# A change to a kernel

A Trainium2 kernel in raw Bass. Each change is traced through the code before it is run; then its result is given, and at the end why.

## The inputs

From the reference program:

~~~python
D_MODEL = 1024
BATCH = 1
SEQ = 1024
DEPTH = 1
MEM_LEN = 256
MLA_HEADS = 8
MLA_NOPE = 64
MLA_ROPE = 32
MLA_V = 64
MLA_Q_RANK = 256
MLA_KV_RANK = 128
FOX_HEADS = 8
FOX_HEAD_DIM = 64
MIX_WIDTH = MLA_HEADS * MLA_V + FOX_HEADS * FOX_HEAD_DIM
IN_COLS = MLA_Q_RANK + MLA_KV_RANK + MLA_ROPE + 3 * FOX_HEADS * FOX_HEAD_DIM + FOX_HEADS
X_HEADS = 4
X_HEAD_DIM = D_MODEL // X_HEADS
N_EXPERTS = 32
TOP_K = 4
D_EXPERT = D_MODEL
SWIGLU_LIMIT = 7.0
SWIGLU_ALPHA = 1.702
ROPE_THETA = 10000.0
Q_BLOCK = 128
EPS = 1e-6
kernel_name = "hymba_mla_fox_memxattn_moe"
_drawn_inputs = setup_inputs
def setup_inputs(seed: int = 0) -> dict:
    key = jax.random.key(seed)
    ks = jax.random.split(key, 32)
    f32 = jnp.float32
    L = DEPTH
    nrm = lambda k, shape, fan_in: jax.random.normal(k, shape, f32) * (fan_in ** -0.5)
    gain = lambda k, shape: 1.0 + 0.02 * jax.random.normal(k, shape, f32)
    small = lambda k, shape: 0.01 * jax.random.normal(k, shape, f32)
    return {
        "x": jax.random.normal(ks[0], (BATCH, SEQ, D_MODEL), f32),
        "mem": jax.random.normal(ks[1], (BATCH, MEM_LEN, D_MODEL), f32),
        "ln_mix": gain(ks[2], (L, D_MODEL)),
        "w_in": nrm(ks[3], (L, D_MODEL, IN_COLS), D_MODEL),
        "q_norm": gain(ks[4], (L, MLA_Q_RANK)),
        "w_q_up": nrm(ks[5], (L, MLA_Q_RANK, MLA_HEADS * (MLA_NOPE + MLA_ROPE)), MLA_Q_RANK),
        "kv_norm": gain(ks[6], (L, MLA_KV_RANK)),
        "w_kv_up": nrm(ks[7], (L, MLA_KV_RANK, MLA_HEADS * (MLA_NOPE + MLA_V)), MLA_KV_RANK),
        "b_forget": jax.random.uniform(ks[8], (L, FOX_HEADS), f32, minval=1.0, maxval=4.0),
        "g_out_mla": gain(ks[9], (L, MLA_HEADS * MLA_V)),
        "g_out_fox": gain(ks[10], (L, FOX_HEADS * FOX_HEAD_DIM)),
        "w_o": nrm(ks[11], (L, MIX_WIDTH, D_MODEL), MIX_WIDTH),
        "ln_cross": gain(ks[12], (L, D_MODEL)),
        "mem_norm": gain(ks[13], (L, D_MODEL)),
        "w_xq": nrm(ks[14], (L, D_MODEL, D_MODEL), D_MODEL),
        "w_mem_kv": nrm(ks[15], (L, D_MODEL, 2 * D_MODEL), D_MODEL),
        "w_xo": nrm(ks[16], (L, D_MODEL, D_MODEL), D_MODEL),
        "ln_ffn": gain(ks[17], (L, D_MODEL)),
        "w_router": nrm(ks[18], (L, D_MODEL, N_EXPERTS), D_MODEL),
        "b_router": small(ks[19], (L, N_EXPERTS)),
        "w_gate_up": nrm(ks[20], (L, N_EXPERTS, D_MODEL, 2 * D_EXPERT), D_MODEL),
        "b_gate_up": small(ks[21], (L, N_EXPERTS, 2 * D_EXPERT)),
        "w_down": nrm(ks[22], (L, N_EXPERTS, D_EXPERT, D_MODEL), D_EXPERT),
        "b_down": small(ks[23], (L, N_EXPERTS, D_MODEL)),
        "ln_final": gain(ks[24], (D_MODEL,)),
    }
def setup_inputs(seed=0):
    import zlib
    import numpy as np
    out = dict(_drawn_inputs(seed))
    spreads = {}
    factors = {'ln_cross': 5.987,
     'mem_norm': 4.406,
     'b_gate_up': 39.974,
     'b_down': 45.84,
     'ln_final': 8.115,
     'ln_ffn': 5.517,
     'b_router': 6.986}
    for name, (base, spread) in spreads.items():
        noise = np.random.default_rng([zlib.crc32(name.encode()), seed]).standard_normal(out[name].shape)
        drawn = base * np.exp(spread * noise) if base else spread * noise
        out[name] = __import__('jax').numpy.asarray(drawn.astype(out[name].dtype))
    for name, factor in factors.items():
        out[name] = (out[name] * factor).astype(out[name].dtype)
    return out
~~~

## The kernel

This version passes the check below. Parts that the changes do not touch are left out, as marked.

~~~python
from contextlib import ExitStack
import concourse.bass as bass
import numpy as np
from concourse import mybir
F32 = mybir.dt.float32
BF16 = mybir.dt.bfloat16
I32 = mybir.dt.int32
U32 = mybir.dt.uint32
ALU = mybir.AluOpType
ACT = mybir.ActivationFunctionType
AX = mybir.AxisListType.X
P = 128
# ... lines 13 to 16 left out
        self.full = sem(name + "_full")
        self.free = sem(name + "_free")
        self.base = 0
    def after(self, fills):
        later = object.__new__(Handoff)
        later.full, later.free, later.base = self.full, self.free, self.base + fills
        return later
def shapes(x, mem, w_q_up, w_router, w_in):
    class S:
        pass
    S.T, S.D = x.shape[1:]
    S.NT, S.KD = S.T // P, S.D // P
    S.M = mem.shape[1]
    S.MT = S.M // P
    S.QR, S.KR, S.RO = 256, 128, 32
    S.H, S.DN, S.DV = 8, 64, 64
    S.DQ = S.DN + S.RO
    S.FW = S.H * S.DV
    S.LAT = S.QR + S.KR + S.RO + S.H
    S.IN = S.LAT + 3 * S.FW
    S.XH, S.XD = 4, S.D // 4
    S.E = w_router.shape[-1]
    S.TOP = 4
    S.CAP = 256
    S.MORE = S.T * S.TOP // (S.CAP + 1)
    S.ITEMS = S.E + S.MORE
    S.CLASSES = 6
    return S
def build(nc, S, a, out):
    T, D, NT, KD, H, FW, E, CAP = S.T, S.D, S.NT, S.KD, S.H, S.FW, S.E, S.CAP
    ctx = ExitStack()
    with ctx:
        def sem(name):
            return ctx.enter_context(nc.semaphore(name))
        base = (nc.sbuf_base + 63) // 64 * 64
# ... lines 52 to 98 left out
        more = keep("more", [P, 4, E])
# ... lines 100 to 116 left out
        v_mla = r("v_mla", [P, NT, FW])
        v_fox = r("v_fox", [P, NT, FW])
        r = Region(134, 207)
        w_in = r("w_in", [P, KD, S.IN])
        w_qu = r("w_qu", [P, 2, H * S.DQ])
# ... lines 122 to 126 left out
        lat = r("lat", [P, S.LAT])
# ... lines 128 to 139 left out
        q_sb = r("q_sb", [P, H, S.DQ])
        rot = r("rot", [P, 2, H, S.RO])
        krot = r("krot", [P, 2, S.RO])
        st_q = [r(f"st_q{g}", [S.DQ, 4, P]) for g in range(2)]
# ... lines 144 to 168 left out
        q_mla, k_mla = r("q_mla", [S.DQ, 2, T]), r("k_mla", [S.DQ, 2, T])
# ... lines 170 to 175 left out
        mix_out = [[r(f"mix_out{n}_{s}", [P, S.MT, MIX]) for s in range(2)]
# ... lines 177 to 229 left out
        glu = [r(f"glu{b}", [P, CAP]) for b in range(2)]
        lin = [r(f"lin{b}", [P, CAP]) for b in range(2)]
        sig = [r(f"sig{b}", [P, CAP]) for b in range(2)]
        ix = r("ix", [P, 2, 2])
        ixs = r("ixs", [P, 4])
        ixp = r("ixp", [P, 4])
        gidx = r("gidx", [P, 2], I32)
        sidx = r("sidx", [P, 4], I32)
        share = r("share", [P, 2])
        ov = r("ov", [P, 8, NQ])
        h_out = Region(15, 47)("h_out", [P, NT, D])
        last_rows = Region(59, 63)("last_rows", [P, D])
        g_fin = r("g_fin", [P, D])
        expert_b = r("expert_b", [BP, E], BF16)
        this_b = r("this_b", [BP, P], BF16)
        b_fp = nc.alloc_sbuf_tensor_at("b_fp", [BP, D], F32, offset=base + 71 * 1024)
        b_mid = nc.alloc_sbuf_tensor_at("b_mid", [BP, D], BF16, offset=base + 75 * 1024)
        b_thrice = nc.alloc_sbuf_tensor_at("b_thrice", [P, KD, BP], F32, offset=base + 75 * 1024)
        sum_f = r("sum_f", [P, NT])
        rstd_f = r("rstd_f", [P, NT])
        sum_l, rstd_l = r("sum_l", [P, 2]), r("rstd_l", [P, 2])
        def scratch(name, shape, dt=F32):
            return nc.dram_tensor(name, shape, dt, kind="Internal").ap()
        d_q = scratch("d_q", [H, S.DQ, T])
        d_k = scratch("d_k", [H, S.DQ, T])
        d_fq = scratch("d_fq", [FW, T])
        d_fk = scratch("d_fk", [FW, T])
        d_cneg = scratch("d_cneg", [H, T])
        d_rr = scratch("d_rr", [2, 2, T])
        d_vw = scratch("d_vw", [S.XH * S.M, D])
        d_xn = scratch("d_xn", [T, D])
        d_sum = scratch("d_sum", [T, D])
        d_gate = scratch("d_gate", [T * E, 1])
        bank = [ctx.enter_context(nc.psum_tensor(f"bank{b}", [P, 512], F32)) for b in range(4)]
        wide = [ctx.enter_context(nc.psum_tensor(f"wide{b}", [P, 1024], F32)) for b in range(2)]
        pt = bank[0:2]
        pp = bank[2:4]
        def bank_u(g):
            return wide[0][:, g * 512:(g + 1) * 512]
# ... lines 269 to 283 stand in the diff
        B_TILES = [6, 0, 7, 1, 5, 2, 4, 3]
        assert sorted(B_TILES) == list(range(NT))
        B_PAIRS = [(y, i) for y in range(2) for i in B_TILES]
        B_ROWS = (NT, NP - 1)
        B_MIX = [(NT + 2 * (n // S.MT), n // S.MT, n % S.MT) for n in range(S.XH * S.MT)]
        assert S.XH * S.MT * P == S.XH * S.M and B_MIX[-1][0] < NP - 1
        B_VALUES = [1 if p < NT - 1 and p % 2 or p == NP - 1 else 0 for p in range(NP)]
        B_PO = [B_VALUES.count(0), B_VALUES.count(1) + S.XH]
        def b_values_use(p):
            b = B_VALUES[p]
            return b, B_VALUES[:p + 1].count(b) + (S.XH if p == NP - 1 else 0)
        def b_mix_use(hd):
            return B_VALUES[:NT].count(1) + hd + 1
        def b_groups():
            used, at_, plan, rows_ = [0, 0], 0, [], []
            def take():
                nonlocal at_
                b = at_ % 2
                at_ += 1
                used[b] += 1
                return b, used[b]
            for p, (_, i) in enumerate(B_PAIRS):
                plan.append([[take() for _ in range(i // 4 + 1)] for _ in range(2)])
                if p in B_ROWS:
                    rows_.append(take())
            return plan, rows_, used
        def b_next(h, p, last):
            if p + 1 < NP:
                return h, p + 1
            return None if last else (h + 1, 0)
        def b_turn_first(p, nxt):
            return nxt is not None and p >= NT and B_PAIRS[nxt[1]][0] == 1 and B_PAIRS[p][1] >= 4
        def b_loop(eng, body):
            with eng.Fori(0, HP - 1) as h:
                body(h, False)
            body(HP - 1, True)
        B_PLAN, B_PLAN_ROWS, B_PT = b_groups()
        assert B_PT[0] == B_PT[1]
        ld = {n: sem("ld_" + n) for n in (
# ... lines 323 to 338 left out
        a_pt = [m_pt[b].after(S.MT * KD // 8) for b in range(2)]
        a_pp = [m_pp[b].after((KD // 2 + S.MT * D // 512) // 2) for b in range(2)]
        b_pt = [a_pt[b].after(A_PT[b] * NT) for b in range(2)]
        b_po = [a_pp[b].after(2 * NT) for b in range(2)]
# ... lines 343 to 402 left out
        def x_use(kinds, kind, i):
            places = [x for x in x_order if x[0] in kinds]
            if isinstance(i, int):
# ... lines 406 to 409 left out
        def x_pt_use(b, kind, i):
            use = x_use("TPR", kind, i)
            return x_pt[b].base + (0 if isinstance(use, int) and use == 1 else use)
# ... lines 413 to 420 left out
        def further_blocks(eng, body, at_first, at_last, some=None):
            some = any_further(eng) if some is None else some
# ... lines 423 to 459 left out
        def _(sp):
# ... lines 461 to 464 left out
            load(const[:, :], a["const"], ld["small"])
            load(gains[:, :], a["gains"], ld["small"])
            for g in range(KD // 2):
                load(w_mem_k[:, :, g * 2 * P:(g + 1) * 2 * P],
                     rows(a["w_mem_kv"][0])[:, :, g * 2 * P:(g + 1) * 2 * P], mem_k_in[g])
            load(w_mem_v[:, :, :], rows(a["w_mem_kv"][0])[:, :, D:2 * D], ld["w_mem_v"])
            load(bf_row[:, :], a["b_forget"][0].partition_broadcast(P), ld["swapped"])
            load(br_row[:, :], a["b_router"][0].partition_broadcast(P), ld["swapped"])
            for c in range(2):
                for g in range(2):
                    load(swapped[g * S.DN:(g + 1) * S.DN, c, :],
                         a["const"][(1 - g) * S.DN:(2 - g) * S.DN, 2 * c * P:(2 * c + 1) * P], ld["swapped"])
            w = rows(a["w_in"][0])
            cut = S.LAT - H
            load(w_in[:, :, 0:cut], w[:, :, 0:cut], ld["w_in"])
            load(w_in[:, :, cut:S.LAT], w[:, :, S.IN - H:S.IN], ld["w_in"])
            load(w_in[:, :, S.LAT:S.IN], w[:, :, cut:S.IN - H], ld["w_in"])
            load(w_qu[:, :, :], rows(a["w_q_up"][0]), ld["w_in"])
            for c in range(2):
                load(w_ku[:, c * H * S.DN:(c + 1) * H * S.DN].rearrange("p (h d) -> p h d", h=H),
                     a["w_kv_up"][0].rearrange("p (h c d) -> p c h d", h=H, c=2)[:, c, :, :], ld["w_in"])
            load(x_sb[:, :], a["x"][0, 0:P, :], a_x.full)
            barrier(sp, 1)
            load(cos[:, :, :], a["cos"].rearrange("(t p) c -> p t c", p=P), ld["rope"])
            load(sin[:, :, :], a["sin"].rearrange("(t p) c -> p t c", p=P), ld["rope"])
            def load_x(i):
                sp.wait_ge(a_x.free, 2 * i)
                load(x_sb[:, :], a["x"][0, bass.ds(i * P, P), :], a_x.full)
            def store_qk(i):
                now = bass.ds(i * P, P)
                for g, dst in ((FQ, d_fq), (FK, d_fk)):
                    sp.wait_ge(a_st[g].full, i + 1)
                    sp.dma_start(dst[:, now].rearrange("(c p) t -> p c t", p=P),
                                 st_f[g - FQ][:, :, :]).then_inc(a_st[g].free, 16)
                sp.wait_ge(a_st[KR_].full, i + 1)
                sp.dma_start(d_k[:, S.DN:, now].rearrange("h d t -> d h t"),
                             st_kr[:, :].unsqueeze(1).to_broadcast([S.RO, H, P])).then_inc(a_st[KR_].free, 16)
                sp.wait_ge(a_st[KN].full, i + 1)
# ... lines 503 to 509 stand in the diff
                sp.wait_ge(a_st[CNEG].full, i + 1)
                sp.dma_start(d_cneg[:, now], cneg_sb[:, :]).then_inc(a_st[CNEG].free, 16)
            with sp.Fori(0, NT - 1) as i:
                load_x(i + 1)
                store_qk(i)
            def first_heads(c0, c1, s):
                for dst, src in ((q_mla, d_q), (k_mla, d_k)):
                    load(dst[:, :, c0:c1], src[0:2, :, c0:c1].rearrange("h d t -> d h t"), s)
            for g in (Q0, KN, KR_):
                sp.wait_ge(a_st[g].free, a_st_free(g, NT - 1))
            sp.wait_ge(b_in[0].free, 1)
            first_heads(0, T - P, b_in[0].full)
            store_qk(NT - 1)
            for g in (Q0, KN, KR_):
                sp.wait_ge(a_st[g].free, a_st_free(g, NT))
            first_heads(T - P, T, ld["last_heads"])
            for g in range(7):
                sp.wait_ge(a_st[g].free, a_st_free(g, NT))
            barrier(sp, 2)
            def load_mla(h):
                sp.wait_ge(b_in[0].free, h + 1)
                for dst, src in ((q_mla, d_q), (k_mla, d_k)):
                    load(dst[:, :, :], src[bass.ds(h * 2, 2), :, :].rearrange("h d t -> d h t"), b_in[0].full)
            def mix_load(h, last=False):
                if last:
                    sp.wait_ge(b_v, 2 * HP - 1)
                load(mix_w[last][:, :, :], rows(a["w_xo"][0])[:, :, bass.ds(h * MIX, MIX)], mix_in)
            def mix_store(h, hd, last=False):
                s = hd % 2
                sp.wait_ge(mix_full, mix_full_done + S.XH * h + hd + 1)
                sp.dma_start(d_vw[hd * S.M:(hd + 1) * S.M, bass.ds(h * MIX, MIX)].rearrange("(u m) n -> m u n", u=S.MT),
                             mix_out[last][s][:, :, :]).then_inc(mix_free[s], 16)
            def load_fox(h):
                sp.wait_ge(b_in[1].free, h + 1)
                for dst, src in ((q_fox, d_fq), (k_fox, d_fk)):
                    load(dst[:, :], src[bass.ds(h * P, P), :], b_in[1].full)
                sp.wait_ge(b_cneg.free, h + 1)
                for a_ in range(2):
# ... lines 548 to 644 left out
        def _(po):
# ... lines 646 to 725 left out
            power(rstd[:, CN:CN + 2 * NT], sums[:, CN:CN + 2 * NT], FW, 2 * NT).then_inc(c_rstd, 1)
# ... lines 727 to 836 left out
                    bounds_check=T - 1, oob_is_err=False).then_inc(e_y.free, 16)
                po.wait_ge(e_y.free, 32 * E)
                po.sem_inc(e_left, 1)
            def po_further(i):
                gather(i + 1)
                shares(i)
                scatter(i)
            further_blocks(po, po_further, put_last_rows, lambda: norm_factors(len(F_TILES) + 1),
                           further)
        @block.scalar
        def _(ac):
            for t in range(S.MT):
                ac.wait_ge(mem_in[t], 16)
                ac.activation(mem_n[:, t, :], mem_sb[:, t, :], ACT.Square, accum_out=mem_ss[:, t:t + 1])
                ac.drain().then_inc(m_ss, 1)
            for t in range(S.MT):
                ac.wait_ge(m_rs, t + 1)
                ac.activation(mem_n[:, t, :], mem_sb[:, t, :], ACT.Copy, scale=mem_ss[:, 2 + t:3 + t]).then_inc(m_n, 1)
            ac.wait_ge(a_x.full, 16)
            ac.activation(wide[1][:, :], x_sb[:, :], ACT.Square, accum_out=mem_ss[:, 4:5])
            ac.drain().then_inc(a_ss, 1)
            ac.wait_ge(a_rstd, 1)
            ac.activation(x_sb[:, :], x_sb[:, :], ACT.Copy, scale=mem_ss[:, 5:6])
            ac.drain().then_inc(a_scaled, 1)
            ac.sem_inc(a_x.free, 1)
            barrier(ac, 1)
            for g in range(7):
                ac.sem_inc(a_st[g].free, A_STORES[g])
            for hd in (a_pc, *a_pu, *b_in, b_cneg, *b_s):
                ac.sem_inc(hd.free, 1)
            def a_pre(i):
                ac.wait_ge(a_x.full, 16 * (i + 1))
                ac.activation(sq_a[:, :], x_sb[:, :], ACT.Square, accum_out=st_a[:, 0:1])
                ac.drain().then_inc(a_ss, 1)
                ac.sem_inc(a_x.free, 1)
            def x_scaled(i):
                ac.wait_ge(a_rstd, i + 1)
                apart(ac)
                ac.activation(x_sb[:, :], x_sb[:, :], ACT.Copy, scale=rstd_a[:, bass.ds(i, 1)])
# ... lines 876 to 882 stand in the diff
                                  ACT.Copy).then_inc(a_pt[b].free, 1)
                    ac.drain().then_inc(a_st[g].full, 1)
            def a_main(i, more):
                ac.wait_ge(a_fz, i + 1)
                ac.activation(sq_a[:, 0:S.QR], lat[:, 0:S.QR], ACT.Square, accum_out=st_a[:, 2:3])
                ac.activation(sq_a[:, S.QR:S.QR + S.KR], lat[:, S.QR:S.QR + S.KR], ACT.Square,
                              accum_out=st_a[:, 3:4])
                ac.drain().then_inc(a_lss, 1)
                ac.activation(fz[:, 2, :], fz[:, 1, :], ACT.Exp)
                ac.drain()
                ac.activation(fz[:, 3, :], fz[:, 2, :], ACT.Ln, bias=1.0).then_inc(a_fl, 1)
                ac.wait_ge(a_pp[1].full, a_pp[1].base + 2 * i + 1)
                ac.wait_ge(a_st[FQ].free, a_st_free(FQ, i))
                ac.activation(st_f[0].rearrange("p c t -> p (c t)"), pp[1][:, :], ACT.Copy, scale=-SCALE[1])\
                    .then_inc(a_pp[1].free, 1)
                ac.drain().then_inc(a_st[FQ].full, 1)
                ac.wait_ge(a_pp[0].full, a_pp[0].base + 2 * i + 2)
                ac.wait_ge(a_st[FK].free, a_st_free(FK, i))
                ac.activation(st_f[1].rearrange("p c t -> p (c t)"), pp[0][:, :], ACT.Copy)\
                    .then_inc(a_pp[0].free, 1)
                ac.drain().then_inc(a_st[FK].full, 1)
                if more:
                    a_pre(i + 1)
                hq = H // 2
                for g in range(2):
                    ac.wait_ge(a_pu[g].full, 2 * i + 1)
                    ac.activation(q_sb[:, hq * g:hq * (g + 1), :],
                                  bank_u(g)[:, 0:hq * S.DQ].rearrange("p (h c) -> p h c", h=hq),
                                  ACT.Copy, scale=-SCALE[0]).then_inc(a_pu[g].free, 1)
                ac.drain().then_inc(a_up, 1)
                ac.wait_ge(a_pu[0].full, 2 * i + 2)
                ac.wait_ge(a_st[KN].free, a_st_free(KN, i))
                ac.activation(st_kn.rearrange("p c t -> p (c t)"), bank_u(0), ACT.Copy).then_inc(a_pu[0].free, 1)
                ac.drain().then_inc(a_st[KN].full, 1)
                ac.wait_ge(a_pu[1].full, 2 * i + 2)
                ac.activation(v_mla[:, bass.ds(i, 1), :].rearrange("p o c -> p (o c)"), bank_u(1), ACT.Copy)\
# ... lines 919 to 928 stand in the diff
            arrive(ac)
            def b_exp(h, p, a_, first=False):
                y, i = B_PAIRS[p]
                L = P * (i + 1)
                ac.wait_ge(b_low, 2 * NP * h + 2 * p + a_ + 1)
                ph, pb = (h, p - 1) if p else (h - 1, NP - 1)
                if not first and B_PAIRS[pb][1] < 4:
                    b, k = B_PLAN[pb][a_][-1]
                    ac.wait_ge(b_pt[b].full, b_pt[b].base + B_PT[b] * ph + k)
                n = y * NP + a_ * NT + i
                e = ac.activation(prob[a_][:, 0:L], (wide, biased)[y][a_][:, 0:L], ACT.Exp, bias=low[:, n:n + 1], scale=-1.0,
                                  accum_out=rs[:, n:n + 1])
                if y == 0:
                    e.then_inc(b_s[a_].free, 1)
                ac.drain().then_inc(b_p[a_], 1)
            def b_second(h, p, a_):
                y, i = B_PAIRS[p]
                if i >= 4:
                    b, k = B_PLAN[p][a_][1]
                    ac.wait_ge(b_pt[b].full, b_pt[b].base + B_PT[b] * h + k)
                    ac.activation(prob_t[0][a_][:, 4:i + 1, :].rearrange("p k t -> p (k t)"), pt[b][:, 0:(i - 3) * P],
                                  ACT.Copy).then_inc(b_pt[b].free, 1)
                    ac.drain().then_inc(b_pta, 1)
            def b_out(h, p):
                (y, i), (b, use) = B_PAIRS[p], b_values_use(p)
                ac.wait_ge(b_po[b].full, b_po[b].base + B_PO[b] * h + use)
                apart(ac)
                ac.activation(o_t[:, bass.ds(h + y * HP, 1), i * P:(i + 1) * P].rearrange("p o t -> p (o t)"), pp[b][:, 0:P],
                              ACT.Copy).then_inc(b_po[b].free, 1)
                ac.drain().then_inc(b_ot, 1)
            def mix_evict(h, hd, last):
                s = hd % 2
                if last and hd == 0:
                    ac.wait_ge(b_v, 2 * HP)
                ac.wait_ge(mix_free[s], mix_free_done[s] + 16 * (S.XH // 2 * h + hd // 2 + 1))
                ac.wait_ge(b_po[1].full, b_po[1].base + B_PO[1] * h + b_mix_use(hd))
                ac.activation(mix_out[last][s][:, :, :].rearrange("p u n -> p (u n)"), pp[1][:, :], ACT.Copy)\
                    .then_inc(b_po[1].free, 1)
                ac.drain().then_inc(mix_full, 1)
# ... lines 968 to 1014 left out
            def x_body(i, before, more=True):
# ... lines 1016 to 1023 left out
                if more:
                    x_queries(i + 1)
                if before is not None:
                    x_square(before)
                if before is not None:
                    r_rows(before)
# ... lines 1030 to 1074 left out
            def step(i, e, before, first=False, last=False):
                for m in range(KD):
                    ac.wait_ge(e_glu, KD * i + m + 1)
                    ac.activation(sig[m % 2][:, :], glu[m % 2][:, :], ACT.Sigmoid, scale=1.702).then_inc(e_sig, 1)
                    if m == 1 and before is not None:
                        rows_back(before)
# ... lines 1081 to 1118 left out
        def _(pe):
# ... lines 1120 to 1140 left out
            pe.wait_ge(m_ss, S.MT + n)
            n = 0
            for g in range(KD // 2):
                b = n % 2
                pe.wait_ge(mem_k_in[g], 16)
                pe.wait_ge(m_pp[b].free, n // 2 + 1)
                for j in range(2):
                    c = 2 * g + j
                    m = product(pp[b][:, j * S.M:(j + 1) * S.M],
                                [(w_mem_k[:, k, c * P:(c + 1) * P], mem_t[:, k, :]) for k in range(KD)])
                m.then_inc(m_pp[b].full, 1)
                n += 1
            pe.wait_ge(ld["w_mem_v"], 16)
            for g in range(KD // 2):
                b = n % 2
                pe.wait_ge(m_pp[b].free, n // 2 + 1)
                for j in range(2):
                    c = 2 * g + j
                    m = product(pp[b][:, j * S.M:(j + 1) * S.M],
                                [(w_mem_v[:, k, c * P:(c + 1) * P], mem_t[:, k, :]) for k in range(KD)])
                m.then_inc(m_pp[b].full, 1)
                n += 1
            def turn(use, b, srcs):
                pe.wait_ge(a_pt[b].free, use)
                return transposes(pt[b], srcs, ident).then_inc(a_pt[b].full, 1)
            def x_in(i):
                pe.wait_ge(a_scaled, i + 1)
                for b in range(2):
                    turn(a_in_use(b, i), b, [x_sb[:, j * P:(j + 1) * P] for j in range(4 * b, 4 * b + 4)])
            def project(i, b, k, c0, c1, between={}):
                pe.wait_ge(a_pp[b].free, a_pp[b].base + 2 * i + k)
                for kk in range(KD):
                    m = pe.matmul(pp[b][:, 0:c1 - c0], xt[:, kk, :], w_in[:, kk, c0:c1], start=kk == 0, stop=kk == KD - 1)
                    if kk in between:
                        between[kk]()
                m.then_inc(a_pp[b].full, 1)
            def features(i, b, k, c0):
                pe.wait_ge(a_pp[b].free, a_pp[b].base + 2 * i + k)
                for c in range(FW // P):
# ... lines 1180 to 1189 stand in the diff
                features(i, 1, 1, S.LAT)
                pe.wait_ge(a_latn, i + 1)
                turn(a_pt[0].base + A_PT[0] * i + 2, 0, [*(latn[:, j, :] for j in range(3)), kr_rows[:, :]])
                features(i, 0, 2, S.LAT + FW)
                pe.wait_ge(a_latt, i + 1)
                hq = H // 2
                for g in range(2):
                    pe.wait_ge(a_pu[g].free, 2 * i + 1)
                    w = hq * S.DQ
                    product(bank_u(g)[:, 0:w], [(lat_t[:, kk, :], w_qu[:, kk, g * w:(g + 1) * w]) for kk in range(2)])\
                        .then_inc(a_pu[g].full, 1)
                def keys_up():
                    pe.wait_ge(a_pu[0].free, 2 * i + 2)
                    for c in range(H // 2):
                        m = product(bank_u(0)[:, c * P:(c + 1) * P], [(w_ku[:, c * P:(c + 1) * P], lat_t[:, 2, :])])
# ... lines 1205 to 1216 stand in the diff
            pe.wait_ge(ld["w_in"], 96)
            with pe.Fori(0, NT - 1) as i:
                a_tile(i, True)
            a_tile(NT - 1, False)
            arrive(pe)
            for g in range(2):
                pe.wait_ge(a_pu[g].free, 2 * NT + 1)
            pe.wait_ge(a_pc.free, NT + 1)
            def scores(h, p, a_):
                i = B_PAIRS[p][1]
                L = P * (i + 1)
                if p == 0 and a_ == 0:
                    pe.wait_ge(b_in[0].full, 32 * (h + 1))
                if i == NT - 1:
                    pe.wait_ge(ld["last_heads"], 32)
                pe.wait_ge(b_s[a_].free, NP * h + p + 1)
                for c in range(0, L, 512):
                    w = min(512, L - c)
                    pe.matmul(wide[a_][:, c:c + w], q_mla[:, a_, i * P:(i + 1) * P], k_mla[:, a_, c:c + w], start=True,
                              stop=c + w < L)
                pe.matmul(wide[a_][:, L - P:L], ident_b[:, :], mask_b[:, :], start=False, stop=True)\
                    .then_inc(b_s[a_].full, 1)
            def scores_pair(h, p):
                i = B_PAIRS[p][1]
                L = P * (i + 1)
                if p == NT:
                    pe.wait_ge(b_in[1].full, 32 * (h + 1))
                for a_ in range(2):
                    pe.wait_ge(b_s[a_].free, NP * h + p + 1)
                half = [slice(a_ * S.DN, (a_ + 1) * S.DN) for a_ in range(2)]
                for c in range(0, L, 512):
                    w = min(512, L - c)
                    for a_ in range(2):
                        pe.matmul(wide[a_][:, c:c + w], q_fox[half[a_], i * P:(i + 1) * P], k_fox[half[a_], c:c + w],
                                  start=True, stop=c + w < L)
                for idn, tri_mask, stop in ((ident_b, mask_b, False), (ident_x, mask_x, True)):
                    for a_ in range(2):
                        m = pe.matmul(wide[a_][:, L - P:L], idn[half[a_], :], tri_mask[half[a_], :], start=False, stop=stop)
                        if stop:
# ... lines 1256 to 1268 left out
            long_upto = [2 * sum(i >= 4 for _, i in B_PAIRS[:p + 1]) for p in range(NP)]
# ... lines 1270 to 1293 left out
            def b_body(h, last):
                for p in range(NP):
                    y = B_PAIRS[p][0]
                    nxt = b_next(h, p, last)
                    pair = nxt is not None and B_PAIRS[nxt[1]][0] == 1
# ... lines 1299 to 1334 left out
            def x_turn(i, kind):
                last = kind == "R" and isinstance(i, int) and i == NT - 1
# ... lines 1337 to 1360 left out
            def x_out(i, done=None):
                pe.wait_ge(x_pxt, i + 1)
                for g in range(2):
                    if g == 1 and done is not None:
# ... lines 1365 to 1382 left out
            def x_body(i, before, done, ahead=2):
# ... lines 1384 to 1394 left out
                if before is not None:
                    x_out(before, done)
# ... lines 1397 to 1401 left out
                if done is not None:
# ... lines 1403 to 1429 left out
            def if_second(n, yes, no):
                if n is None:
# ... lines 1432 to 1527 left out
            def whole(i, before, w, n_before, later, look_ahead=None):
# ... lines 1529 to 1531 left out
                if before is not None:
                    if_second(n_before, lambda: e_turn_out(before, (0, 1)), nothing)
                e_gate_up(i, 2, 3, w)
                if before is not None:
                    if_second(n_before, lambda: e_turn_out(before, (2, 3)), no_second_rows)
# ... lines 1537 to 1545 left out
                if look_ahead is not None:
# ... lines 1547 to 1587 left out
                        else:
                            up_to(end, w, level - 1)
            for c, w in enumerate(reversed(WIDTHS)):
                up_to(below[c], w, LEVELS)
            assert S.T * S.TOP <= E * P
            def pe_further(i):
                whole(i, None, CAP, None, None)
                e_turn_out(i, beyond=True)
            further_blocks(pe, pe_further, nothing, nothing)
        @block.vector
        def _(ve):
            def scaled(dst, src, g, k, w):
                return ve.tensor_tensor(dst, src.rearrange("p (k t) -> p k t", k=k),
                                        g.unsqueeze(2).to_broadcast([P, k, w]), ALU.mult)
            for hd in (*m_pt, *m_pp):
                ve.sem_inc(hd.free, 1)
            ve.wait_ge(ld["small"], 32)
            n = 0
            for t in range(S.MT):
                for g in range(KD // 4):
                    b = n % 2
                    ve.wait_ge(m_pt[b].full, n // 2 + 1)
                    scaled(mem_t[:, 4 * g:4 * g + 4, t * P:(t + 1) * P], pt[b][:, :], g_mem[:, 4 * g:4 * g + 4], 4, P)\
                        .then_inc(m_pt[b].free, 1)
                    ve.drain().then_inc(m_ss, 1)
                    n += 1
            n = 0
            for g in range(KD // 2):
                b = n % 2
                ve.wait_ge(m_pp[b].full, n // 2 + 1)
                ve.tensor_copy(km[:, 2 * g:2 * g + 2, :].rearrange("p k t -> p (k t)"), pp[b][:, :])\
                    .then_inc(m_pp[b].free, 1)
                n += 1
            for g in range(KD // 2):
                b = n % 2
                ve.wait_ge(m_pp[b].full, n // 2 + 1)
                ve.tensor_copy(vm_t[:, 2 * g:2 * g + 2, :].rearrange("p k t -> p (k t)"), pp[b][:, :])\
                    .then_inc(m_pp[b].free, 1)
                n += 1
# ... lines 1627 to 1635 stand in the diff
                ve.sem_inc(a_x.free, 1)
            def a_tile(i, more):
                ve.wait_ge(a_pp[0].full, a_pp[0].base + 2 * i + 1)
                ve.tensor_copy(lat[:, :], pp[0][:, 0:S.LAT]).then_inc(a_pp[0].free, 1)
                ve.drain()
                ve.tensor_tensor(fz[:, 0, :], lat[:, S.LAT - H:S.LAT], bf_row[:, :], ALU.add)
                ve.drain()
                ve.tensor_scalar(fz[:, 4, :], fz[:, 0, :], -1.0, None, ALU.mult)
                ve.drain()
                ve.tensor_tensor(fz[:, 1, :], fz[:, 0, :], fz[:, 4, :], ALU.min)
                ve.drain().then_inc(a_fz, 1)
                ci = cos[:, bass.ds(i, 1), :]
                si = sin[:, bass.ds(i, 1), :]
                hr = S.RO // 2
                kp = lat[:, S.QR + S.KR:S.QR + S.KR + S.RO]
                c1, s1 = ci.rearrange("p o c -> p (o c)"), si.rearrange("p o c -> p (o c)")
                ve.tensor_tensor(krot[:, 0, :], kp, c1, ALU.mult)
                ve.tensor_tensor(krot[:, 1, 0:hr], kp[:, hr:], s1[:, 0:hr], ALU.mult)
                ve.tensor_tensor(krot[:, 1, hr:], kp[:, 0:hr], s1[:, hr:], ALU.mult)
                ve.drain()
                ve.tensor_tensor(kr_rows[:, :], krot[:, 0, :], krot[:, 1, :], ALU.add)
                ve.wait_ge(a_lrstd, i + 1)
                ve.tensor_scalar(latn[:, 0:2, :].rearrange("p k c -> p (k c)"), lat[:, 0:S.QR], st_a[:, 6:7], None,
                                 ALU.mult)
                ve.tensor_scalar(latn[:, 2, :], lat[:, S.QR:S.QR + S.KR], st_a[:, 7:8], None, ALU.mult)
                ve.drain().then_inc(a_latn, 1)
                ve.wait_ge(a_fl, i + 1)
                ve.tensor_scalar(fz[:, 4, :], fz[:, 0, :], 0.0, None, ALU.min)
                ve.drain()
                ve.tensor_tensor(fz[:, 5, :], fz[:, 4, :], fz[:, 3, :], ALU.subtract)
                ve.drain().then_inc(a_logf, 1)
                ve.wait_ge(a_pt[0].full, a_pt[0].base + A_PT[0] * i + 2)
                scaled(lat_t[:, :, :], pt[0][:, 0:3 * P], g_lat, 3, P)
                ve.drain().then_inc(a_latt, 1)
                ve.wait_ge(a_st[KR_].free, a_st_free(KR_, i))
                ve.tensor_copy(st_kr[:, :], pt[0][0:S.RO, 3 * P:4 * P]).then_inc(a_pt[0].free, 1)
                ve.drain().then_inc(a_st[KR_].full, 1)
                ve.wait_ge(a_up, i + 1)
                qp = q_sb[:, :, S.DN:]
                ve.tensor_tensor(rot[:, 0, :, :], qp, ci.to_broadcast([P, H, S.RO]), ALU.mult)
                ve.tensor_tensor(rot[:, 1, :, 0:hr], qp[:, :, hr:], si[:, :, 0:hr].to_broadcast([P, H, hr]), ALU.mult)
                ve.tensor_tensor(rot[:, 1, :, hr:], qp[:, :, 0:hr], si[:, :, hr:].to_broadcast([P, H, hr]), ALU.mult)
                ve.drain()
# ... lines 1679 to 1685 stand in the diff
                    .then_inc(a_st[6].full, 1)
                ve.tensor_tensor(rsum[:, :], rsum[:, :], fz[:, 5, :], ALU.add)
                ve.drain().then_inc(a_pc.free, 1)
            x_copies_a(0)
            ve.wait_ge(ld["rope"], 32)
            with ve.Fori(0, NT - 1) as i:
                a_tile(i, True)
            a_tile(NT - 1, False)
            arrive(ve)
            def row_low(h, p, a_):
                y, i = B_PAIRS[p]
                L = P * (i + 1)
                n = y * NP + a_ * NT + i
                ve.wait_ge(b_s[a_].full, NP * h + p + 1)
                if y == 0:
                    ve.tensor_reduce(low[:, n:n + 1], wide[a_][:, 0:L], AX, ALU.min)
                    ve.drain().then_inc(b_low, 1)
                    if p == NT - 1 and a_ == 1:
                        ve.sem_inc(b_in[0].free, 1)
                else:
                    if p == NT and a_ == 0:
                        ve.wait_ge(b_cneg.full, 32 * (h + 1))
                    ve.wait_ge(b_p[a_], NP * h + p)
                    apart(ve)
                    ve.tensor_tensor_reduce(biased[a_][:, 0:L], wide[a_][:, 0:L], cneg[a_][:, 0:L], 1.0, 3e38, ALU.add,
                                            ALU.min, low[:, n:n + 1]).then_inc(b_s[a_].free, 1)
                    ve.drain().then_inc(b_low, 1)
                    if p == NP - 1 and a_ == 1:
                        ve.sem_inc(b_in[1].free, 1)
                        ve.sem_inc(b_cneg.free, 1)
            def turned_copy(h, p, a_):
                b, k = B_PLAN[p][a_][0]
                m = min(4, B_PAIRS[p][1] + 1)
                ve.wait_ge(b_pt[b].full, b_pt[b].base + B_PT[b] * h + k)
                ve.tensor_copy(prob_t[p % 2][a_][:, 0:m, :].rearrange("p k t -> p (k t)"), pt[b][:, 0:m * P])\
                    .then_inc(b_pt[b].free, 1)
                ve.drain().then_inc(b_ptd, 1)
            def inverse(h, y):
                for a_ in range(2):
# ... lines 1725 to 1733 left out
            def b_body(h, last):
                for p in range(NP):
                    y = B_PAIRS[p][0]
                    nxt = b_next(h, p, last)
                    pair = nxt is not None and B_PAIRS[nxt[1]][0] == 1
# ... lines 1739 to 1794 left out
            def r_copies(i):
# ... lines 1796 to 1800 left out
                if not (isinstance(i, int) and i == NT - 1):
# ... lines 1802 to 1808 left out
            def r_select(i):
# ... lines 1810 to 1825 left out
                upto = run_all[:, 0:E] if isinstance(i, int) and i == NT - 1 else tile(run_b, i + 1)
                ve.tensor_tensor(upto, tile(run_b, i), tile(sel, i), ALU.add)
                ve.drain()
            def x_body(i, before, done, more=True):
# ... lines 1830 to 1841 left out
                if more:
                    x_copies_in(i + 2)
                if done is not None:
                    r_copies(done)
                if before is not None:
                    x_residual(before)
# ... lines 1848 to 1852 left out
                if done is not None:
# ... lines 1854 to 1989 left out
            def items_beyond():
                for b in range(3):
                    ve.tensor_scalar(more[:, b, :], cnt[:, :], float(CAP * (b + 1)), None, ALU.is_gt)
                ve.drain()
                ve.tensor_tensor(more[:, 0, :], more[:, 0, :], more[:, 1, :], ALU.add)
                ve.drain()
                ve.tensor_tensor(more[:, 0, :], more[:, 0, :], more[:, 2, :], ALU.add)
                ve.memset(more[:, 1, :], 1.0)
                ve.drain()
                ve.tensor_tensor_scan(more[:, 2, :], more[:, 1, :], more[:, 0, :], 0.0, ALU.mult, ALU.add)
                ve.drain()
                q_row = iota[:, 0:NQ]
                total = more[:, 2, :].unsqueeze(1).to_broadcast([P, NQ, E])
                ve.tensor_tensor(le[:, :, :], total, q_row.unsqueeze(2).to_broadcast([P, NQ, E]), ALU.is_le)
                ve.drain()
                ve.tensor_tensor(le2[:, :, :], le[:, :, :], more[:, 0:1, :].to_broadcast([P, NQ, E]), ALU.mult)
# ... lines 2006 to 2041 left out
            def norm(first, squared, between=None):
                for n, (t0, t1) in enumerate(F_TILES):
                    for t in range(t0, t1):
                        if between is None and t == 0:
# ... lines 2046 to 2049 left out
                        if between is not None:
# ... lines 2051 to 2077 left out
def kernel(**inputs):
# ... lines 2079 to 2083 left out
    S = shapes(v["x"], v["mem"], v["w_q_up"], v["w_router"], v["w_in"])
# ... lines 2085 to 2091 left out
    S.NCONST = const.shape[1]
# ... lines 2093 to 2096 left out
    E, KD, D = S.E, S.KD, S.D
# ... lines 2098 to 2119 left out
~~~

## The check

Each version is built for the chip and then run in the instruction-level simulator with its race detector on. The run must end, and the outputs must be finite and agree with the reference within bounds. A version can fail by a data race, a semaphore race, a deadlock, NaN or inf, wrong values, a read of memory that it has not written, or a refusal by the build. The simulator fills memory that was never written with NaN and refuses most reads of bytes that still belong to an earlier tile. The race detector takes semaphore waits and drains, with what follows from them, as order. Queue order serves between TensorE's matmuls and transposes, except in the row-tile case below; on another engine it does not order a compute instruction's write after an earlier compute instruction's read, whatever the distance. It also counts as data races, when nothing orders them, two engines on one PSUM bank and 32-partition quadrant, reads included; two matmuls from different row tiles of one tiling mode into one bank and quadrant; and two Pool instructions in which different Q7 cores both read or both write the same 16 partitions, the cores being counted from each operand's start partition. A wait on an engine's compute instruction covers its earlier compute instructions. Most reads of SBUF or PSUM bytes last written under another tensor's name are refused, padding included.

## Change 1, to the kernel above

~~~diff
--- before.py
+++ after.py
@@ -269,15 +269,15 @@
         bank_c = wide[1]
         pp2 = [wide[0][:, 0:512], wide[0][:, 512:1024]]
         SCALE = [float(S.DQ) ** -0.5, float(S.DN) ** -0.5]
-        A_ST = [(1, 1, S.DQ), (0, 2, S.DQ)]
+        A_ST = [(1, S.DQ), (0, S.DQ)]
         A_PT = [3, 2]
         Q0, Q1, KN, KR_, FQ, FK, CNEG = range(7)
         A_STORES = [16, 16, 32, 16, 16, 16, 16]
         def a_in_use(b, i):
-            return a_pt[b].base + 1 + A_PT[b] * i
+            return a_pt[b].base + (1 if isinstance(i, int) and i == 0 else A_PT[b] * i)
         def a_st_use(g, i):
-            b, k, _ = A_ST[g]
-            return a_pt[b].base + A_PT[b] * i + 1 + k
+            b = A_ST[g][0]
+            return a_pt[b].base + A_PT[b] * i + (A_PT[b] if isinstance(i, int) and i == NT - 1 else A_PT[b] + 1)
         def a_st_free(g, i):
             return A_STORES[g] * (i + 1)
         NP = 2 * NT
@@ -503,7 +503,7 @@
                 for j in range(2):
                     sp.dma_start(d_k.rearrange("(c j) d t -> j d c t", j=2)[j, 0:S.DN, :, now],
                                  st_kn[j * S.DN:(j + 1) * S.DN, :, :]).then_inc(a_st[KN].free, 16)
-                for g in (Q0, Q1):
+                for g in (Q1, Q0):
                     sp.wait_ge(a_st[g].full, i + 1)
                     sp.dma_start(d_q[4 * g:4 * g + 4, :, now].rearrange("h d t -> d h t"),
                                  st_q[g][:, :, :]).then_inc(a_st[g].free, 16)
@@ -876,7 +876,7 @@
                 ac.drain().then_inc(a_scaled, 1)
             def turned_out(gs, i):
                 for g in gs:
-                    b, _, top = A_ST[g]
+                    b, top = A_ST[g]
                     ac.wait_ge(a_st[g].free, a_st_free(g, i))
                     ac.wait_ge(a_pt[b].full, a_st_use(g, i))
                     ac.activation(st_q[g][:, :, :], pt[b][0:top, :].rearrange("p (h t) -> p h t", h=4),
@@ -919,10 +919,10 @@
                     .then_inc(a_pu[1].free, 1)
                 if more:
                     x_scaled(i + 1)
-                turned_out((Q0, Q1), i)
                 ac.wait_ge(a_pp[1].full, a_pp[1].base + 2 * i + 2)
                 ac.activation(v_fox[:, bass.ds(i, 1), :].rearrange("p o c -> p (o c)"), pp[1][:, :],
                               ACT.Copy).then_inc(a_pp[1].free, 1)
+                turned_out((Q1, Q0), i)
             with ac.Fori(0, NT - 1) as i:
                 a_main(i, True)
             a_main(NT - 1, False)
@@ -1180,10 +1180,9 @@
                     m = product(pp[b][:, c * P:(c + 1) * P],
                                 [(w_in[:, kk, c0 + c * P:c0 + (c + 1) * P], xt[:, kk, :]) for kk in range(KD)])
                 m.then_inc(a_pp[b].full, 1)
-            def turn_queries(i):
+            def turn_queries(i, g):
                 pe.wait_ge(a_qk, i + 1)
-                for g in (Q0, Q1):
-                    turn(a_st_use(g, i), A_ST[g][0], [q_sb[:, 4 * g + j, :] for j in range(4)])
+                turn(a_st_use(g, i), A_ST[g][0], [q_sb[:, 4 * g + j, :] for j in range(4)])
             def a_tile(i, more):
                 pe.wait_ge(a_xt, i + 1)
                 project(i, 0, 1, 0, S.LAT)
@@ -1205,12 +1204,13 @@
                     m.then_inc(a_pu[0].full, 1)
                     pe.wait_ge(a_pu[1].free, 2 * i + 2)
                     product(bank_u(1), [(lat_t[:, 2, :], w_ku[:, 512:1024])]).then_inc(a_pu[1].full, 1)
-                project(i, 1, 2, S.LAT + 2 * FW, S.IN, {0: keys_up, 5: lambda: turn_queries(i)})
-                if more:
-                    x_in(i + 1)
+                project(i, 1, 2, S.LAT + 2 * FW, S.IN,
+                        {0: keys_up, 3: lambda: x_in(i + 1)} if more else {0: keys_up})
+                turn_queries(i, Q1)
                 pe.wait_ge(a_logf, i + 1)
                 pe.wait_ge(a_pc.free, i + 1)
                 product(bank_c[0:H, 0:P], [(fz[:, 5, :], tri), (rsum[:, :], ones[:, :])]).then_inc(a_pc.full, 1)
+                turn_queries(i, Q0)
             x_in(0)
             arrive(pe)
             pe.wait_ge(init, 8)
@@ -1627,9 +1627,11 @@
             barrier(ve, 1)
             ve.wait_ge(ld["swapped"], 96)
             ve.memset(rsum[:, :], 0.0)
-            def x_copies_a(i):
+            def x_copies_a(i, before=None):
                 for g in range(2):
                     ve.wait_ge(a_pt[g].full, a_in_use(g, i))
+                    if g == 1 and before is not None:
+                        ve.wait_ge(a_pp[1].full, a_pp[1].base + 2 * before + 2)
                     scaled(xt[:, 4 * g:4 * g + 4, :], pt[g][:, :], g_mix[:, 4 * g:4 * g + 4], 4, P)\
                         .then_inc(a_pt[g].free, 1)
                 ve.drain().then_inc(a_xt, 1)
@@ -1679,7 +1681,7 @@
                 ve.tensor_tensor(qp, rot[:, 0, :, :], rot[:, 1, :, :], ALU.add)
                 ve.drain().then_inc(a_qk, 1)
                 if more:
-                    x_copies_a(i + 1)
+                    x_copies_a(i + 1, i)
                 ve.wait_ge(a_pc.full, i + 1)
                 ve.wait_ge(a_st[6].free, 16 * (i + 1))
                 ve.tensor_copy(cneg_sb[:, :], bank_c[0:H, 0:P])\
~~~

### Trace

1. Hunks in order.
   - Tables: `A_ST` loses its middle field, and `a_in_use` and `a_st_use` give new use numbers on `a_pt[0]`/`a_pt[1]` (PSUM `pt[0]`, `pt[1]`).
   - sync queue: `store_qk` stores Q1 before Q0 (`st_q`, `d_q`, `a_st[Q0/Q1]`).
   - scalar: the unpack becomes `b, top`.
   - scalar `a_main`: the `v_fox` copy from `pp[1]` now precedes `turned_out((Q1, Q0), i)`.
   - tensor: `turn_queries(i, g)` turns one group.
   - tensor `a_tile`: `x_in(i + 1)` moves inside the `project` loop after `kk` = 3. Q1 is turned after `project`, Q0 after the `bank_c` product.
   - vector: `x_copies_a(i, before=None)` adds a wait on `a_pp[1].full` before writing `xt[:, 4:8, :]`.
   - vector: the caller passes `i` as `before`.

2. Use numbers on `pt[0]`, relative to base, by tensor issue order.
   - `x_in(0)` is use 1.
   - Tile 0: the latn turn is `A_PT[0] * i + 2` = 2, `x_in(1)` is 3, Q1 is 4.
   - Tile 1: 5, 6, 7. Tile 3: 11, 12, 13. Tile 6: 20, 21, 22.
   - Tile 7 has no `x_in`: 23, then Q1 = 24.
   - Formulas: `a_in_use(0, i+1)` = 3(i+1), giving 3, 6, 12, 21. `a_st_use(Q1, i)` = 3i + 4, giving 4, 7, 13, 22, and for the integer 7 it is 3·7 + 3 = 24.
   All match, and `b_pt` starts at base + 24.

3. `pt[1]`.
   - `x_in(0)` is 1. Tile 0: `x_in(1)` 2, Q0 3. Tile 3: 8, 9. Tile 6: 14, 15. Tile 7: Q0 16.
   - Formulas: 2(i+1) gives 2, 8, 14; 2i + 3 gives 3, 9, 15; the last is 2·7 + 2 = 16, which is `A_PT[1] * NT`.
   - Does the `isinstance` test choose wrongly inside `Fori(0, NT - 1)`? The loop covers 0 to 6 with a runtime `i`, so the general branch is taken. Tile 7 and `x_in(0)`/`x_copies_a(0)` get Python integers. The right branch is taken each time.

4. Can `a_pt[b].free` be met by the wrong increment, since scalar and vector both add to it? On `pt[0]`, Q1 needs free ≥ 3i + 4, reached only when `scaled(xt[:, 0:4...])` retires use 3i + 3. The next latn turn needs 3i + 5, reached only by the scalar read of Q1. The tensor engine issues each next use only after the previous consumer, so just one increment is ever outstanding. `pt[1]` alternates the same way: vector frees 2i + 2, scalar frees 2i + 3. `full` comes from the tensor engine alone. No semaphore race.

5. Is `xt` overwritten while `project(i, 1, 2, ...)` still reads it?
   - `between[kk]()` runs after the matmul of that `kk`, so `x_in(i+1)` comes after `kk` = 0..3, and matmuls 4..7 follow.
   - Vector g = 0 writes `xt[:, 0:4, :]` after `a_pt[0].full` ≥ 3i + 3. That increment sits on a transpose issued after matmul 3. The Trainium skill's tensor page says MATMULs start and complete in program order, so reads of slices 0..3 are covered.
   - Both `features` calls read all of `xt`, and they are earlier on the same queue.
   - g = 1 writes slices 4..7. `a_pt[1].full` alone would not cover matmuls 4..7, which is a real hazard. The new wait asks for `a_pp[1].full` ≥ base + 2i + 2.

6. Is 2i + 2 the right count? `pp[1]` gets `features(i, 1, 1, S.LAT)` as 2i + 1 and `project(i, 1, 2, ...)` as 2i + 2. For i = 0 that is 2, i = 3 gives 8, i = 6 gives 14. The increment is on the `kk` = 7 matmul. Use 2i + 3 cannot begin before `pe.wait_ge(a_xt, i + 2)`, which follows this copy. The hazard closes on that wait.

7. Transposes inside an accumulation group: `pp[1]` is `bank[3]`, and the transposes write `bank[0]` and `bank[1]`. The PSUM page confines a first matmul's clearing to the bank it writes. `keys_up` writes `wide[0]`, also separate. The partial sum in `pp[1]` survives.

8. Deadlock, tile i.
   - At `kk` = 3 the tensor engine waits `a_scaled` ≥ i + 2. Scalar reaches `x_scaled(i + 1)` after `v_mla`, which needs `a_pu[1].full` from `keys_up`, already issued at `kk` = 0.
   - `x_in` also needs `a_pt[0].free` ≥ 3i + 3, from the vector `st_kr` copy, and `a_pt[1].free` ≥ 2i + 2, from the scalar Q0 copy of tile i − 1. For i = 0 the latter comes from `x_copies_a(0)`.
   - Scalar then waits `a_pp[1].full` ≥ 2i + 2. `project` needs nothing scalar does after `x_scaled(i + 1)`. With `turned_out` moved later, that wait no longer sits behind the query turns.
   - Vector g = 1 waits for the end of `project`, which no longer contains `turn_queries`, so it does not depend on later vector work.
   - Q1 then needs `a_qk` ≥ i + 1, issued before `x_copies_a`, and the g = 0 free. The `bank_c` product needs `a_logf` and `a_pc.free` ≥ i + 1, both earlier. Q0 needs the g = 1 free.
   - Vector then gets `a_pc.full`. No cycle.

9. Last tile, i = 7: the dictionary is `{0: keys_up}`. Q1 waits `a_pt[0].free` ≥ 24, given by `st_kr` for use 23. Q0 waits `a_pt[1].free` ≥ 16, given by scalar for use 15. Both end.

10. `q_sb` reuse: scalar writes `q_sb` for tile i + 1 in the next `a_main`. It has already waited on both `a_pt` full counts in `turned_out`, so all eight tensor reads of `q_sb` are done. The vector reads and rotated writes come before `a_qk`, which the tensor engine waited on. Ordered.

11. `x_sb`: the tensor engine reads it earlier than before, but after `a_scaled` ≥ i + 2. The reload `load_x(i + 2)` waits `a_x.free` ≥ 2(i + 2), needing the vector increment after both full waits. Those cover all eight transposes.

12. `fz`, `rsum`, `bank_c`: the product still sits between `a_logf`/`a_pc.free` and `a_pc.full`, and vector changes `rsum` only after `a_pc.full`. The later Q0 turn touches neither.

13. Sync queue: scalar raises `a_st[Q1].full` then `a_st[Q0].full`, and the stores wait in that order. `st_q[g]` is rewritten only after `a_st_free(g, i)` = 16(i + 1), that is, the initial 16 plus i stores. The early `first_heads(0, T - P, ...)` reads heads 0 and 1, which lie in Q0, and waits `a_st[Q0].free` ≥ 128, i.e. stores of tiles 0..6. Swapping the two stores leaves this exact.

14. Entry to the attention phase: `arrive(pe)` still follows the last Q0 turn. Turns there start from bases 24 and 16 and need the Q copies freed. `pp[1]` needs the `v_fox` free. `v_fox` is written earlier on scalar than before, and drains in `turned_out` now follow it. The region layout there and the Pool part of this phase are left out, and the diff changes neither.

15. Forecast. The counts close for first, middle and last trips, the wait graph has no cycle, and every moved read has a covering wait. The riskiest new access is the early overwrite of `xt[:, 4:8, :]` while `project` is unfinished; `ve.wait_ge(a_pp[1].full, a_pp[1].base + 2 * before + 2)` closes it. A pass is expected, with the remaining doubt in unprinted lines.

Verdict before the run: it passes the check (chance of passing: 92 in 100).

### Result

The version passed the check. It also gave the right result on a Trainium2 chip.

## Why change 1 passed

A near version failed with a data race:

~~~text
RaceCondition: Single-core race (core 0)
WRITE(xt_93) without proper synchronization with prior op READ(xt_93) which is PE instruction #272, but this WRITE is only synchronized with PE instructions through #271.
Prior Instruction I-3261 :  PE Matmult out=[dt.float32@bank3_set:[[512, 128], [1, 512]]] in=[dt.float32@w_in_89_set+9288:[[15680, 128], [1, 512]], dt.float32@xt_93_set+512:[[1024, 128], [1, 128]]] start_tensor_calc=False stop_tensor_calc=False tile_size=(128, 128) tile_position=(0, 0) 
[cut]
~~~

From that version to this one (the hunks that bear on the fault; 3 others are left out):

~~~diff
--- before.py
+++ after.py
@@ -1208,8 +1207,9 @@
                 project(i, 1, 2, S.LAT + 2 * FW, S.IN,
                         {0: keys_up, 3: lambda: x_in(i + 1)} if more else {0: keys_up})
-                turn_queries(i)
+                turn_queries(i, Q1)
                 pe.wait_ge(a_logf, i + 1)
                 pe.wait_ge(a_pc.free, i + 1)
                 product(bank_c[0:H, 0:P], [(fz[:, 5, :], tri), (rsum[:, :], ones[:, :])]).then_inc(a_pc.full, 1)
+                turn_queries(i, Q0)
             x_in(0)
             arrive(pe)
@@ -1628,7 +1628,9 @@
             ve.wait_ge(ld["swapped"], 96)
             ve.memset(rsum[:, :], 0.0)
-            def x_copies_a(i):
+            def x_copies_a(i, before=None):
                 for g in range(2):
                     ve.wait_ge(a_pt[g].full, a_in_use(g, i))
+                    if g == 1 and before is not None:
+                        ve.wait_ge(a_pp[1].full, a_pp[1].base + 2 * before + 2)
                     scaled(xt[:, 4 * g:4 * g + 4, :], pt[g][:, :], g_mix[:, 4 * g:4 * g + 4], 4, P)\
                         .then_inc(a_pt[g].free, 1)
@@ -1680,5 +1682,5 @@
                 ve.drain().then_inc(a_qk, 1)
                 if more:
-                    x_copies_a(i + 1)
+                    x_copies_a(i + 1, i)
                 ve.wait_ge(a_pc.full, i + 1)
                 ve.wait_ge(a_st[6].free, 16 * (i + 1))
~~~

The easiest place to break is the vector write of `xt[:, 4:8, :]`. `x_in(i + 1)` now runs right after the `kk` = 3 matmul of `project(i, 1, 2, ...)`, so matmuls `kk` = 4..7 still have to read slices 4..7 when `a_pt[1].full` rises. For g = 0 the wait on `a_pt[0].full` is enough, because slices 0..3 were read earlier on the tensor queue. For g = 1 the new `ve.wait_ge(a_pp[1].full, a_pp[1].base + 2 * before + 2)` waits for the increment on the `kk` = 7 matmul.

The near version has the same early `x_in`, but its `x_copies_a(i)` lacks this wait. Its message names PE #272 reading `xt_93` at +512, which is slice 4 (4·128). The `w_in` offset 9288 is 4·1960 + 1448, so `kk` = 4 from column `S.LAT + 2 * FW`, and the output is `bank3`, which is `pp[1]`. The write was ordered only through #271, likely the last transpose of `x_in`. The writer's line is cut; likely it is the g = 1 `scaled` of `x_copies_a`.

The deciding rule, from the check and the message: a write needs a wait that covers the last earlier read by another engine. A wait on a tensor instruction covers earlier ones, not later ones.

The trace in hindsight. The forecast was right. Step 5 decided it: it said `a_pt[1].full` alone would leave matmuls 4..7 uncovered, which is what the near run reports, and step 6 counted 2i + 2 correctly.

Recounted: uses 3i + 3 and 3i + 4 on `pt[0]`, 2i + 2 and 2i + 3 on `pt[1]`, last uses 24 and 16, and 128 for stores of tiles 0..6.

Step 8 relied on the unprinted producer of `a_rstd`, which `x_scaled` waits on. Step 14 named its own left-out lines, the Pool part and the region layout. The clean run settles both doubts for the simulator, and the right result on the chip is reported separately.

To carry over. To carry over: when transposes feeding the next tile's buffer are moved inside the matmul loop that still reads that buffer, check for each slice that the overwriting engine waits on the last matmul that reads it or on a matmul or transpose issued after that one; the transpose's semaphore covers only the matmuls issued before it.
